# A change to a kernel

A Trainium2 kernel in Tile for eight cores. Each change is traced through the code before it is run; then its result is given, and at the end why.

## The inputs

From the reference program:

~~~python
D_MODEL = 2048
BATCH = 1
SEQ = 512
DEPTH = 1
FOX_HEAD_DIM = 128
FOX_WIDTH = D_MODEL // 2
FOX_HEADS = FOX_WIDTH // FOX_HEAD_DIM
RWKV_HEAD_DIM = 64
RWKV_WIDTH = D_MODEL // 2
RWKV_HEADS = RWKV_WIDTH // RWKV_HEAD_DIM
DECAY_LORA = max(32, int(round(D_MODEL ** 0.5 * 1.8 / 32)) * 32)
AAA_LORA = max(32, int(round(D_MODEL ** 0.5 * 1.8 / 32)) * 32)
Q_BLOCK = 128
RMS_EPS = 1e-6
GN_EPS = 64e-5
L2_EPS = 1e-12
FOX_SIZES = (FOX_WIDTH, FOX_WIDTH, FOX_WIDTH, FOX_WIDTH, FOX_HEADS)
RWKV_SIZES = (RWKV_WIDTH, RWKV_WIDTH, RWKV_WIDTH, RWKV_WIDTH, DECAY_LORA, AAA_LORA)
FOX_COLS = sum(FOX_SIZES)
RWKV_COLS = sum(RWKV_SIZES)
IN_COLS = FOX_COLS + RWKV_COLS + 2 * D_MODEL
kernel_name = "fox_rwkv7_gated_parallel_hybrid"
_drawn_inputs = setup_float32
def setup_float32(seed: int = 0) -> dict:
    key = jax.random.key(0)
    ks = jax.random.split(key, 20)
    n = jax.random.normal
    L, D = DEPTH, D_MODEL
    return {
        "x": n(ks[0], (BATCH, SEQ, D), jnp.float32),
        "norm_gain": 1.0 + 0.05 * n(ks[1], (L, D), jnp.float32),
        "w_in": n(ks[2], (L, D, IN_COLS), jnp.float32) * D ** -0.5,
        "fox_forget_bias": 3.0 + 0.5 * n(ks[3], (L, FOX_HEADS), jnp.float32),
        "rwkv_shift_mix": jax.random.uniform(ks[4], (L, RWKV_COLS), jnp.float32),
        "rwkv_w0": jax.random.uniform(ks[5], (L, RWKV_WIDTH), jnp.float32, -6.5, -1.5),
        "rwkv_w2": n(ks[6], (L, DECAY_LORA, RWKV_WIDTH), jnp.float32) * 0.5 * DECAY_LORA ** -0.5,
        "rwkv_a0": 0.1 * n(ks[7], (L, RWKV_WIDTH), jnp.float32),
        "rwkv_a2": n(ks[8], (L, AAA_LORA, RWKV_WIDTH), jnp.float32) * AAA_LORA ** -0.5,
        "rwkv_k_k": 0.85 + 0.05 * n(ks[9], (L, RWKV_WIDTH), jnp.float32),
        "rwkv_k_a": 1.0 + 0.05 * n(ks[10], (L, RWKV_WIDTH), jnp.float32),
        "rwkv_r_k": -0.04 + 0.02 * n(ks[11], (L, RWKV_HEADS, RWKV_HEAD_DIM), jnp.float32),
        "rwkv_ln_w": 1.0 + 0.05 * n(ks[12], (L, RWKV_WIDTH), jnp.float32),
        "rwkv_ln_b": 0.02 * n(ks[13], (L, RWKV_WIDTH), jnp.float32),
        "w_proj_fox": n(ks[14], (L, FOX_WIDTH, D), jnp.float32) * FOX_WIDTH ** -0.5,
        "w_proj_rwkv": n(ks[15], (L, RWKV_WIDTH, D), jnp.float32) * RWKV_WIDTH ** -0.5,
        "w_out": n(ks[16], (L, D, D), jnp.float32) * D ** -0.5,
        "final_norm_gain": 1.0 + 0.05 * n(ks[17], (D,), jnp.float32),
    }
def setup_float32(seed=0):
    import zlib
    import numpy as np
    out = dict(_drawn_inputs(seed))
    spreads = {}
    factors = {'rwkv_w2': 8.0,
     'rwkv_a0': 6.271,
     'rwkv_k_k': 4.531,
     'rwkv_k_a': 4.337,
     'rwkv_r_k': 4.888,
     'rwkv_ln_w': 4.73,
     'rwkv_ln_b': 8.0}
    for name, (base, spread) in spreads.items():
        noise = np.random.default_rng([zlib.crc32(name.encode()), seed]).standard_normal(out[name].shape)
        drawn = base * np.exp(spread * noise) if base else spread * noise
        out[name] = __import__('jax').numpy.asarray(drawn.astype(out[name].dtype))
    for name, factor in factors.items():
        out[name] = (out[name] * factor).astype(out[name].dtype)
    return out
def setup_inputs():
    return {k: jnp.asarray(v).astype(jnp.bfloat16) for k, v in setup_float32(0).items()}
~~~

## The kernel

This version passes the check below. Parts that the changes do not touch are left out, as marked.

~~~python
import math
from concourse import mybir
import concourse.bass as bass
BF = mybir.dt.bfloat16
F32 = mybir.dt.float32
ACT = mybir.ActivationFunctionType
ALU = mybir.AluOpType
AX = mybir.AxisListType
C8 = ("core_a", "core_b", "hbm")
GROUPS = [list(range(8))]
P = 128
T = 512
D = 2048
FOXW = 1024
RB = 4104
# ... lines 16 to 22 stand in the diff
        "fox_forget_bias": v,
        "rwkv_w0": v, "rwkv_a0": v, "rwkv_k_k": v, "rwkv_k_a": v,
        "rwkv_ln_w": v, "rwkv_ln_b": v,
        "rwkv_r_k": (None, C8, None),
        "rwkv_w2": (None, None, C8), "rwkv_a2": (None, None, C8),
        "w_proj_fox": (None, None, C8), "w_proj_rwkv": (None, None, C8),
        "w_out": (None, None, C8),
        "final_norm_gain": (C8,),
    }
def kernel(tc, ins, outs):
    nc = tc.nc
    V = nc.vector
    x = ins["x"][0]
    win = ins["w_in"][0]
    out = outs[0][0]
    spid = nc.sync.partition_id()
    with tc.sbuf_pool(name="const", bufs=1) as cp, tc.sbuf_pool(name="act", bufs=1) as ap, tc.sbuf_pool(name="tmp", bufs=2) as tp, \
            tc.psum_pool(name="pu", bufs=2) as pu, tc.psum_pool(name="pw", bufs=4) as pw, \
            tc.psum_pool(name="ph", bufs=1) as ph:
        def at(shape, dt, name):
            return ap.tile(list(shape), dt, name=name, tag=SHARE.get(name, name))
        def psu(shape=(P, 512), dt=F32):
            return pu.tile(list(shape), dt, name="u", tag="u")
        def psw(shape=(P, 512), dt=F32):
# ... lines 47 to 64 stand in the diff
        def send(dst, src, pat="R p f -> S p R f"):
            i = nsem[0]
            nsem[0] += 1
            inc = cc.remote_dma_broadcast_einops(dst, src, remote_sem=cc.sems[i], repeat=pat)
            cc.wait_inc(cc.sems[i], inc, acquire=[dst])
        chain = []
        def queued(inst, lag=2):
            if len(chain) >= lag:
                tc.add_manual_dep(inst.ins, chain[-lag].ins.name, dep, reason="bounded load queue")
            chain.append(inst)
        def wcols(t, col, n, dyn=None, pieces=1):
            for j in range(pieces):
                kk = 16 // pieces
                rows = win[j * kk * P:(j + 1) * kk * P]
                src = rows[:, bass.ds(spid * (n if dyn is None else dyn) + col, n)]
                with nc.allow_non_contiguous_dma(reason="narrow column slices"):
                    queued(nc.sync.dma_start(out=t[:, j * kk:(j + 1) * kk, :], in_=src.rearrange("(k p) c -> p k c", p=P)))
        w_fvf = at([P, 16, 154], BF, "w_fvf")
        wkr = at([P, 2, 16, P], BF, "w_kr")
        wvz = at([P, 2, 16, P], BF, "w_vz")
        w_k, w_r, w_v, w_zb = wkr[:, 0], wkr[:, 1], wvz[:, 0], wvz[:, 1]
        w_fq = at([P, 16, P], BF, "w_fq")
        w_fk = at([P, 16, P], BF, "w_fk")
        w_fz = at([P, 16, P], BF, "w_fz")
        w_ga = at([P, 16, 256], BF, "w_ga")
        w_gb = at([P, 16, 256], BF, "w_gb")
        wcols(w_fvf[:, :, 0:P], 2048, P)
        wcols(w_fvf[:, :, P:P + 1], 4096, 1)
# ... lines 93 to 134 stand in the diff
        xn = at([P, 1024], BF, "xn")
        ss = tp.tile([P, 1], F32, name="ss")
        nc.scalar.activation(xn[:], xh[:], ACT.Square, accum_out=ss[:])
        pss0 = psw((P, 1))
        nc.tensor.matmul(pss0[:], lhsT=pairm[:], rhs=ss[:], start=True, stop=True)
        ms = tp.tile([P, 1], F32, name="ms")
        nc.vector.tensor_scalar(out=ms[:], in0=pss0[:], scalar1=1.0 / D, scalar2=1e-6, op0=ALU.mult, op1=ALU.add)
        rs = tp.tile([P, 1], F32, name="rs")
        nc.gpsimd.tensor_tensor(out=rs[:], in0=ms[:], in1=mhalf[:, 0:1], op=ALU.pow)
        nc.vector.tensor_scalar(out=xn[:], in0=xh[:], scalar1=rs[:], scalar2=None, op0=ALU.mult)
        hs = at([P, 4, 2, 2, 64], BF, "hs")
        for g in range(4):
# ... lines 147 to 149 left out
            for j in range(2):
# ... lines 151 to 155 left out
                else:
                    for hf in range(2):
                        nc.scalar.activation(hs[:, g, j, hf], pt[:, j, 64 * hf:64 * hf + 64], ACT.Copy,
                                             scale=gc[:, kb + 8 * hf:kb + 8 * hf + 1])
# ... lines 160 to 165 left out
        nc.vector.tensor_copy(wkr[0:1, 1, 0, 0:1], hT[0:1, 0, 0, 0, 0:1])
        wcols(w_r, RB, P, pieces=2)
        wcols(w_v, RB + 2048, P, pieces=2)
        wcols(w_zb, RB + 3072, P, pieces=2)
        wcols(w_fq, 0, P, pieces=2)
        wcols(w_fk, 1024, P, pieces=2)
        wcols(w_fz, 3072, P, pieces=2)
        wcols(w_ga, GA, 256, pieces=2)
        wcols(w_gb, GB, 256, pieces=2)
        w_pfr = at([P, 2, 8, 256], BF, "w_pfr")
        w_pf, w_pr = w_pfr[:, 0], w_pfr[:, 1]
        queued(nc.sync.dma_start(out=w_pf, in_=ins["w_proj_fox"][0].rearrange("(k p) c -> p k c", p=P)))
# ... lines 178 to 244 stand in the diff
        nc.vector.tensor_scalar(out=kah[:, 0:1], in0=pc[:, 19:20], scalar1=0.5, scalar2=None, op0=ALU.mult)
        nc.vector.tensor_scalar(out=kah[:, 1:2], in0=pc[:, 19:20], scalar1=-0.5, scalar2=1.0, op0=ALU.mult, op1=ALU.add)
# ... lines 247 to 265 stand in the diff
                                           in1=t1[0:m, 0:512], op0=ALU.mult, op1=ALU.add)
            return o
        def bt(name, dt=BF, shape=(P, T)):
            return at(shape, dt, name)
        vx = bt("vx", shape=(P, 4, P))
        fl = bt("fl", F32, shape=(P, 4))
        lo = bt("lo", shape=(P, 4, 24))
        for t in range(4):
            ps = psw((P, 154))
            for i, q in enumerate(KORD):
                nc.tensor.matmul(ps[:, 0:153], lhsT=hrhs(q)[:, t * P:(t + 1) * P], rhs=w_fvf[:, kidx(q), 0:153],
                                 start=(i == 0), stop=False)
            nc.tensor.matmul(ps[:, 128:129], lhsT=ones_r[:], rhs=fb[:], start=False, stop=True)
# ... lines 279 to 292 stand in the diff
        nc.tensor.matmul(psd, lhsT=w2[:], rhs=thw[0:96, :], start=True, stop=True)
        sg = bt("sg", F32)
        nc.scalar.activation(sg[:], psd, ACT.Tanh, bias=w0h[:, 0:1], scale=0.5)
        ld = bt("ld", F32)
        V.tensor_scalar(out=ld, in0=sg[:], scalar1=-CDEC / 2, scalar2=-CDEC / 2, op0=ALU.mult, op1=ALU.add)
        cum = bt("cum", F32)
        V.tensor_tensor_scan(cum[:], rst[:].rearrange("p a b -> p (a b)"), ld, 0.0, ALU.mult, ALU.add)
        nc.scalar.activation(E[:, :, 1:65], cum[:].rearrange("p (a b) -> p a b", b=64), ACT.Exp)
        Em = bt("Em")
        nc.scalar.activation(Em[:], cum[:], ACT.Exp, scale=-1.0)
        ks = shifted(proj(w_k), 1, "k")
        kkr = bt("kkr")
        V.tensor_scalar(out=kkr[:], in0=ks[:], scalar1=pc[:, 18:19], scalar2=None, op0=ALU.mult)
        sq = bt("sq")
        nc.scalar.activation(sq[:], kkr[:], ACT.Square)
        pss = psw((P, 4, 2))
        for p in range(4):
            nc.tensor.matmul(pss[:, p, :], lhsT=sq[:, p * P:(p + 1) * P], rhs=bd[:, 0:P:64], start=True, stop=True)
        ssm = bt("ssm", F32, shape=(P, 4, 2))
        V.tensor_scalar(out=ssm[:], in0=pss[:], scalar1=1e-24, scalar2=None, op0=ALU.max)
        rnf = bt("rnf", F32, shape=(P, 4, 2))
        nc.gpsimd.tensor_tensor(out=rnf[:].rearrange("p a b -> p (a b)"), in0=ssm[:].rearrange("p a b -> p (a b)"),
                                in1=mhalf[:], op=ALU.pow)
        rnh = bt("rnh", BF, shape=(P, 4, 2, 64))
        V.tensor_copy(rnh[:], rnf[:].unsqueeze(3).to_broadcast([P, 4, 2, 64]))
        rn = psw((P, 4, P))
        for p in range(4):
# ... lines 320 to 326 stand in the diff
        nc.scalar.activation(tha[:], psa[:], ACT.Tanh, bias=w0h[:, 1:2], scale=0.5)
        av = bt("av")
        V.tensor_scalar(out=av[:], in0=tha[:], scalar1=0.5, scalar2=0.5, op0=ALU.mult, op1=ALU.add)
# ... lines 330 to 336 stand in the diff
            return t[:].rearrange("p (a b) -> p a b", b=64)
        WC = E[:, :, 64:65].to_broadcast([P, 8, 64])
        kt = bt("kt")
        V.tensor_tensor(out=c8(kt), in0=c8(kk), in1=E[:, :, 0:64], op=ALU.mult)
# ... lines 341 to 351 stand in the diff
        def gram(l, r, h):
            ps = psw((P, 4, P))
            for p in range(4):
                nc.tensor.matmul(ps[:, p, :], lhsT=l[64 * h:64 * h + 64, p * P:(p + 1) * P],
                                 rhs=r[64 * h:64 * h + 64, p * P:(p + 1) * P], start=True, stop=True)
            return ps
        def mb(m):
            return m.unsqueeze(1).to_broadcast([P, 4, P])
        idb = mb(ident[:])
        LT, Dm, DT = [], [], []
        GB1 = at([P, 4, 4, P], BF, "GB1")
        GB2 = at([P, 4, 4, P], BF, "GB2")
        for h in range(2):
# ... lines 365 to 375 left out
            V.tensor_tensor(out=dt_, in0=dt_, in1=idb, op=ALU.add)
            DT.append(dt_)
        for s in LEV:
            nb = 64 // s
            def half(t, j, p=None):
                if p is None:
                    return t.rearrange("q (n two s) -> q n two s", two=2, s=s)[:, :, j, :]
                return t[:, p * P:(p + 1) * P].rearrange("q (n two s) -> q n two s", two=2, s=s)[:, :, j, :]
            for h in range(2):
                fD = Dm[h].rearrange("q a b -> q (a b)")
                fDT = DT[h].rearrange("q a b -> q (a b)")
                X = xz[s, h]
# ... lines 388 to 395 stand in the diff
                        nc.tensor.matmul(ps[:, p], lhsT=DT[h][:, p, :], rhs=half(X[:], 0, p), start=True, stop=False)
                        nc.tensor.matmul(ps[:, p], lhsT=ident[:], rhs=half(fD, 0, p), start=False, stop=True)
                    nc.scalar.activation(half(fD, 0), ps[:].rearrange("q a n s -> q (a n) s"), ACT.Copy)
                ps = psw((P, 4, nb, s))
                for p in range(4):
                    nc.tensor.matmul(ps[:, p], lhsT=X[:, p * P:(p + 1) * P], rhs=half(fDT, 1, p), start=True, stop=False)
                    nc.tensor.matmul(ps[:, p], lhsT=ident[:], rhs=half(fDT, 1, p), start=False, stop=True)
                nc.scalar.activation(half(fDT, 1), ps[:].rearrange("q a n s -> q (a n) s"), ACT.Copy)
        vr = shifted(proj(w_v), 2, "v")
        KX = bt("KX", shape=(P, 4, 2, P))
        Vt = bt("Vt", shape=(P, 4, P))
        bht = bt("bht", shape=(P, 4, P))
        kht = bt("kht", shape=(P, 4, P))
        def ttr(src):
            ps = psw((P, 4, P), BF)
            for p in range(4):
                nc.tensor.transpose(ps[:, p, :], src[:, p * P:(p + 1) * P], ident[:])
            return ps
        ps = ttr(kt)
        nc.scalar.activation(KX[:, :, :, 0:64], ps[:].rearrange("q a (h k) -> q a h k", h=2), ACT.Copy)
        ps = ttr(bh)
        nc.scalar.activation(bht[:], ps[:], ACT.Copy)
        ps = ttr(kh)
        nc.scalar.activation(kht[:], ps[:], ACT.Copy)
        ps = ttr(vr)
        V.tensor_copy(Vt[:], ps[:])
        BmT, AbT, AkT = [], [], []
        for h in range(2):
# ... lines 424 to 430 stand in the diff
            for h in range(2):
                nc.tensor.matmul(ps[:, p, h, :], lhsT=BmT[h][:, p, :], rhs=Vt[:, p, 64 * h:64 * h + 64], start=True, stop=True)
        nc.scalar.activation(KX[:, :, :, 64:128], ps[:], ACT.Copy)
        nPQ = bt("nPQ", shape=(P, 4, 2, P))
        for h in range(2):
            ps = psw((P, 4, P))
            for p in range(4):
                nc.tensor.matmul(ps[:, p, :], lhsT=DT[h][:, p, :], rhs=KX[:, p, h, :], start=True, stop=True)
            if h == 0:
                nc.scalar.activation(nPQ[:, :, h, :], ps[:], ACT.Copy, scale=-1.0)
# ... lines 441 to 447 stand in the diff
            for h in range(2):
                po = slice(64 * h, 64 * h + 64)
                for p in range(4):
                    nc.tensor.matmul(hg[e][po, p * 64:(p + 1) * 64], lhsT=nPQ[rw, p, h, 0:64], rhs=bht[rw, p, po],
                                     start=(p == 0), stop=False, skip_group_check=True)
                for p in range(4):
                    o = hg[e][po, 256 + p * 64:256 + (p + 1) * 64]
                    nc.tensor.matmul(o, lhsT=kht[rw, p, po], rhs=Vt[rw, p, po], start=False, stop=False, skip_group_check=True)
                    nc.tensor.matmul(o, lhsT=bht[rw, p, po], rhs=nPQ[rw, p, h, 64:128], start=False, stop=(p == 3),
                                     skip_group_check=True)
            g4 = gtbd.rearrange("q (a two) k -> q a two k", two=2)[:, :, e, :]
            d4 = dW[:].rearrange("q (a two) k -> q a two k", two=2)[:, :, e, :]
            for h in range(2):
                po = slice(64 * h, 64 * h + 64)
                V.tensor_tensor(out=g4[po, :, po], in0=hg[e][po, 0:256].rearrange("q (a k) -> q a k", k=64),
                                in1=d4[po], op=ALU.add)
        ps = psw((P, 4, P))
        for h in range(2):
            for p in range(4):
                nc.tensor.matmul(ps[64 * h:64 * h + 64, p, :], lhsT=nPQ[:, p, h, 0:64], rhs=AbT[h][:, p, :],
# ... lines 468 to 473 stand in the diff
            for p in range(4):
                nc.tensor.matmul(Y[h][po, p * P:(p + 1) * P], lhsT=Vt[:, p, po], rhs=AkT[h][:, p, :],
# ... lines 476 to 481 stand in the diff
            o = hg[e][:, 256 + p * 64:256 + (p + 1) * 64]
            if c > 0:
                for h in range(2):
                    po = slice(64 * h, 64 * h + 64)
                    nc.tensor.matmul(Y[h][po, c * 64:(c + 1) * 64], lhsT=S[po, c, :], rhs=RhT[po, c * 64:(c + 1) * 64],
                                     start=False, stop=(c == 7), skip_group_check=True)
                if c < 7:
# ... lines 489 to 553 stand in the diff
        kT = bt("kT")
        ps = proj(w_fk)
        nc.scalar.activation(kT[:], ps[:], ACT.Copy)
        ps = proj(w_fz)
        fth = bt("fth")
        nc.scalar.activation(fth[:], ps[:], ACT.Tanh, scale=0.5)
        fzs = bt("fzs")
        V.scalar_tensor_tensor(out=fzs[:], in0=fth[:], scalar=1.0, in1=ps[:], op0=ALU.add, op1=ALU.mult)
        PT = [bt(f"PT{k}", shape=(P, 4 - k, P)) for k in range(4)]
        for i in range(4):
            n = (i + 1) * P
            ps = psw()
            nc.tensor.matmul(ps[:, 0:n], lhsT=qT[:, i * P:n], rhs=kT[:, 0:n], start=True, stop=False, skip_group_check=True)
            nc.tensor.matmul(ps[:, i * P:n], lhsT=ident[:], rhs=cneg[:], start=False, stop=True, skip_group_check=True)
            lg = tp.tile([P, T], F32, name="lg")
            V.tensor_add(lg[:, 0:n], ps[:, 0:n], cbn[:, 0:n])
            nm = tp.tile([P, 1], F32, name="nm")
            V.tensor_reduce(out=nm[:], in_=lg[:, 0:n], axis=AX.X, op=ALU.max, negate=True)
            pr = tp.tile([P, T], BF, name="pr")
            sm = tp.tile([P, 1], F32, name="sm")
# ... lines 574 to 580 stand in the diff
            for k in range(i + 1):
                nc.any.tensor_copy(PT[k][:, i - k, :], pst[:, k, :])
        po_ = psw()
        for k in range(4):
            nc.tensor.matmul(po_[:, k * P:T], lhsT=vx[:, k, :], rhs=PT[k][:], start=(k == 0), stop=(k == 3),
# ... lines 586 to 626 stand in the diff
            sq1 = tp.tile([P, 1], F32, name="sq1")
            nc.scalar.activation(jk[:], tt[:], ACT.Square, accum_out=sq1[:])
            V.tensor_mul(snd[:, 0:256], tt[:], fgb[:])
            V.tensor_copy(snd[:, 256:257], sq1[:])
            V.tensor_sub(snd[:, 257:258], sq1[:], snd[:, 256:257])
            rcv = rcvs[t]
            send(rcv, snd[:])
            s2 = tp.tile([P, 1], F32, name="s2")
            V.tensor_reduce(out=s2[:], in_=rcv[:, :, 256:258], axis=AX.XY, op=ALU.add)
            V.tensor_scalar(out=s2[:], in0=s2[:], scalar1=1.0 / D, scalar2=1e-6, op0=ALU.mult, op1=ALU.add)
            r2 = tp.tile([P, 1], F32, name="r2")
# ... lines 638 to 642 left out
~~~

## The check

Each version is built for the chip and then run in the instruction-level simulator with its race detector on. The run must end, and the outputs must be finite and agree with the reference within bounds. A version can fail by a data race, a semaphore race, a deadlock, NaN or inf, wrong values, a read of memory that it has not written, or a refusal by the build. The simulator fills memory that was never written with NaN and refuses most reads of bytes that still belong to an earlier tile. Tile gives a tile its slot at its first write; tiles of one tag take their slots in the order in which the code first writes them, while other ready work may be reordered; a deadlock over slots is found when the kernel is built.

## Change 1, to the kernel above

~~~diff
--- before.py
+++ after.py
@@ -16,7 +16,7 @@
 GA = 4104 + 4288
 GB = GA + 2048
 CDEC = math.exp(-0.5)
-SHARE = {'cbn': 'cum', 'qT': 'Em', 'kT': 'rnh', 'fth': 'kk', 'fzs': 'shk', 'yT': 'kkr', 'dW': 'kkr', 'ysq': 'sq', 'yn': 'b', 'y2': 'av', 'thz': 'thw', 'rk': 'fa', 'bv': 'tha', 'zw': 'shwd', 'bz': 'shad', 'm0': 'sq', 'm1': 'b', 've': 'sg', 'nPQ': 'sg', 'rstd': 'ld', 'yo0': 'w_fq', 'yo1': 'w_fk', 'yo2': 'w_fz', 'yo3': 'w_fvf', 'KX': 'xn', 'xs': 'xh', 'RhT': 'LT0', 'S': 'LT1', 'w_o': 'w_kr', 'w_pfr': 'w_vz'}
+SHARE = {'qT': 'Em', 'kT': 'rnh', 'fth': 'kk', 'fzs': 'shk', 'yT': 'kkr', 'dW': 'kkr', 'ysq': 'sq', 'yz': 'b', 'y2': 'av', 'thz': 'thw', 'rk': 'fa', 'bv': 'tha', 'zw': 'shwd', 'bz': 'shad', 'm0': 'sq', 'm1': 'b', 'nPQ': 'sg', 'yo0': 'w_fq', 'yo1': 'w_fk', 'yo2': 'w_fz', 'yo3': 'w_fvf', 'KX': 'xn', 'xs': 'xh', 'RhT': 'LT0', 'S': 'LT1', 'w_o': 'w_kr', 'w_pfr': 'w_vz'}
 def input_shard_spec():
     v = (None, C8)
     return {
@@ -47,18 +47,17 @@
             return pw.tile(list(shape), dt, name="w", tag="w")
         dep = mybir.DependencyInfo(mybir.DependencyClass.Sync, mybir.DependencyReason.DATA)
         prg = cp.tile([16, P], BF, name="prg")
-        nc.scalar.dma_start(out=prg[:], in_=ins["norm_gain"][0].rearrange("(k p) -> k p", p=P))
+        nc.sync.dma_start(out=prg[:], in_=ins["norm_gain"][0].rearrange("(k p) -> k p", p=P))
         xh = at([P, 1024], BF, "xh")
         for hf in range(2):
             nc.sync.dma_start(out=xh[64 * hf:64 * hf + 64, :], in_=x[bass.ds(spid * 64, 64), 1024 * hf:1024 * hf + 1024])
         hT = at([P, 4, 4, 8, 64], BF, "hT")
-        lor = [at([96, T], BF, f"lor{j}") for j in range(2)]
+        lor = at([96, 2, T], BF, "lor")
         oa_all = at([P, 8, T], BF, "oa_all")
-        ob_all = at([P, 8, T], BF, "ob_all")
+        ob_all = [at([P, 8, 256], BF, f"ob_all{j}") for j in range(2)]
         mall = [hT[:, 2 * j:2 * j + 2].rearrange("p a b c t -> p (a b c t)").rearrange("p (r f) -> p r f", r=8) for j in range(2)]
-        rcvs = [at([P, 8, 260], BF, f"rcv{t}")[:] for t in range(2)]
-        rcvs += [t[:].rearrange("p a b -> p (a b)")[:, 0:2080].rearrange("p (a b) -> p a b", b=260) for t in (oa_all, ob_all)]
-        shared = [hT[:], lor[0][:], lor[1][:], oa_all[:], ob_all[:], rcvs[0], rcvs[1]]
+        rcvs = [at([P, 8, 260], BF, f"rcv{t}")[:] for t in range(4)]
+        shared = [hT[:], lor[:], oa_all[:], ob_all[0][:], ob_all[1][:]] + rcvs
         cm = tc.collective(replica_groups=GROUPS, shared_outs=shared, sems=14)
         cc = cm.__enter__()
         nsem = [0]
@@ -93,42 +92,90 @@
         wcols(w_fvf[:, :, 129:141], RB + 4096, 12)
         wcols(w_fvf[:, :, 141:153], RB + 4192, 12)
         prm = cp.tile([16, P], BF, name="prm")
-        nc.vector.memset(prm[:], 0.0)
+        V.memset(prm[:], 0.0)
         mu = ins["rwkv_shift_mix"]
-        nc.scalar.dma_start(out=prm[11:13, 0:96], in_=mu[0, 4096:4288].rearrange("(a b) -> a b", b=96))
-        for j, n in enumerate(["rwkv_w0", "rwkv_a0", "rwkv_k_k", "rwkv_k_a"]):
-            nc.scalar.dma_start(out=prm[j:1 + j, :], in_=ins[n][0:1, :])
-        nc.sync.dma_start(out=prm[7:11, :],
-                          in_=mu[0, 0:4096].rearrange("(a c) -> a c", c=1024)[:, bass.ds(spid * P, P)])
-        nc.scalar.dma_start(out=prm[4:5, :], in_=ins["rwkv_r_k"].rearrange("o h n -> o (h n)"))
-        nc.scalar.dma_start(out=prm[5:6, :], in_=ins["rwkv_ln_w"][0:1, :])
-        nc.scalar.dma_start(out=prm[6:7, :], in_=ins["rwkv_ln_b"][0:1, :])
         w2 = at([96, P], BF, "w2")
         a2 = at([96, P], BF, "a2")
-        nc.scalar.dma_start(out=w2[:], in_=ins["rwkv_w2"][0])
-        nc.scalar.dma_start(out=a2[:], in_=ins["rwkv_a2"][0])
         fb = cp.tile([1, 1], BF, name="fb")
-        nc.scalar.dma_start(out=fb[:], in_=ins["fox_forget_bias"][0:1, :])
         fgb = cp.tile([P, 256], BF, name="fgb")
-        nc.scalar.dma_start(out=fgb[:], in_=ins["final_norm_gain"][:].partition_broadcast(P))
+        ld_ = nc.sync.dma_start
+        ld_(out=fb[:], in_=ins["fox_forget_bias"][0:1, :])
+        ld_(out=prm[11:13, 0:96], in_=mu[0, 4096:4288].rearrange("(a b) -> a b", b=96))
+        for j, n in enumerate(["rwkv_w0", "rwkv_a0", "rwkv_k_k", "rwkv_k_a"]):
+            ld_(out=prm[j:1 + j, :], in_=ins[n][0:1, :])
+        ld_(out=prm[7:11, :], in_=mu[0, 0:4096].rearrange("(a c) -> a c", c=1024)[:, bass.ds(spid * P, P)])
+        ld_(out=w2[:], in_=ins["rwkv_w2"][0])
+        ld_(out=a2[:], in_=ins["rwkv_a2"][0])
+        ld_(out=prm[4:5, :], in_=ins["rwkv_r_k"].rearrange("o h n -> o (h n)"))
+        ld_(out=prm[5:6, :], in_=ins["rwkv_ln_w"][0:1, :])
+        ld_(out=prm[6:7, :], in_=ins["rwkv_ln_b"][0:1, :])
         wcols(w_k, RB + 1024, P)
         ident = cp.tile([P, P], BF, name="ident")
         nc.gpsimd.memset(ident[:], 1.0)
         nc.gpsimd.affine_select(out=ident[:], in_=ident[:], pattern=[[-1, P]], compare_op=ALU.is_equal,
                                 fill=0.0, base=0, channel_multiplier=1)
         mhalf = cp.tile([P, 8], F32, name="mhalf")
-        nc.gpsimd.memset(mhalf[:], -0.5)
+        V.memset(mhalf[:], -0.5)
         ones_r = cp.tile([1, P], BF, name="ones_r")
-        nc.gpsimd.memset(ones_r[:], 1.0)
+        V.memset(ones_r[:], 1.0)
+        warm = tp.tile([P, 8], F32, name="warm")
+        nc.scalar.activation(warm[:], mhalf[:], ACT.Square)
         def sel(t, pattern, op, base, cm, fill=0.0):
             nc.gpsimd.affine_select(out=t, in_=t, pattern=pattern, compare_op=op, fill=fill, base=base,
                                     channel_multiplier=cm)
+        def ones(shape, name, v=1.0, dt=BF):
+            t = cp.tile(list(shape), dt, name=name)
+            V.memset(t[:], v)
+            return t
+        bd = ones([P, P], "bd")
+        sel(bd[:], [[-64, 2], [0, 64]], ALU.is_ge, 0, 1)
+        sel(bd[:], [[64, 2], [0, 64]], ALU.is_ge, 63, -1)
+        LEV = [2, 4, 8, 16, 32]
+        mx = {}
+        for s in LEV:
+            nb = 64 // s
+            m = ones([P, nb], f"mx{s}")
+            sel(m[:], [[-2 * s, nb]], ALU.is_ge, -s, 1)
+            sel(m[:], [[2 * s, nb]], ALU.is_ge, 2 * s - 1, -1)
+            mx[s] = m
+        m_ui = cp.tile([P, P], BF, name="m_ui")
+        V.tensor_copy(m_ui[:], bd[:])
+        sel(m_ui[:], [[1, P]], ALU.is_ge, 0, -1)
+        m_su = cp.tile([P, P], BF, name="m_su")
+        V.tensor_copy(m_su[:], bd[:])
+        sel(m_su[:], [[1, P]], ALU.is_gt, 0, -1)
+        m2 = ones([P, 64, 2], "m2", 0.0)
+        V.memset(m2[:, :, 0], -1.0)
+        sel(m2[:, :, 0], [[-2, 64]], ALU.is_equal, -1, 1)
+        m2t = ones([P, 64, 2], "m2t", 0.0)
+        V.memset(m2t[:, :, 1], 1.0)
+        sel(m2t[:, :, 1], [[-2, 64]], ALU.is_equal, 0, 1)
+        ut = ones([P, 4, P], "ut")
+        sel(ut[:, 0, :], [[1, P]], ALU.is_ge, 0, -1)
+        cneg = ones([P, P], "cneg", 0.0)
+        sel(cneg[:], [[-1, P]], ALU.is_ge, 0, 1, fill=-1e30)
+        bd64 = cp.tile([P, P], BF, name="bd64")
+        V.tensor_scalar(out=bd64[:], in0=bd[:], scalar1=1.0 / 64, scalar2=None, op0=ALU.mult)
+        cmat = cp.tile([P, P], BF, name="cmat")
+        V.tensor_sub(cmat[:], ident[:], bd64[:])
+        m_nsu = cp.tile([P, P], BF, name="m_nsu")
+        V.tensor_scalar(out=m_nsu[:], in0=m_su[:], scalar1=-1.0, scalar2=None, op0=ALU.mult)
+        rst = ones([P, 8, 64], "rst", 1.0, F32)
+        V.memset(rst[:, :, 0:1], 0.0)
+        i2 = cp.tile([P, 64], BF, name="i2")
+        V.tensor_copy(i2[0:64, :], ident[0:64, 0:64])
+        V.tensor_copy(i2[64:128, :], ident[64:128, 64:128])
+        xz = {(s, h): ones([P, 512], f"xz{s}_{h}", 0.0) for s in LEV for h in range(2)}
+        gtbd = ones([P, 8, P], "gtbd", 0.0)
+        E = at([P, 8, 65], BF, "E")
+        V.memset(E[:, :, 0:1], 1.0)
+        epsg = ones([P, 1], "epsg", 64e-5, F32)
         pgs = psw((P, 16), BF)
         nc.tensor.transpose(pgs[:], prg[:], ident[0:16, 0:16])
         gc = cp.tile([P, 16], F32, name="gc")
         nc.vector.tensor_copy(gc[:], pgs[:])
         pairm = cp.tile([P, P], F32, name="pairm")
-        nc.vector.memset(pairm[:], 0.0)
+        V.memset(pairm[:], 0.0)
         for i0 in range(2):
             for j0 in range(2):
                 nc.vector.tensor_copy(pairm[64 * i0:64 * i0 + 64, 64 * j0:64 * j0 + 64], ident[64 * i0:64 * i0 + 64, 64 * i0:64 * i0 + 64])
@@ -178,67 +225,13 @@
         queued(nc.sync.dma_start(out=w_pr, in_=ins["w_proj_rwkv"][0].rearrange("(k p) c -> p k c", p=P)))
         w_o = at([P, 16, 256], BF, "w_o")
         queued(nc.sync.dma_start(out=w_o[:], in_=ins["w_out"][0].rearrange("(k p) c -> p k c", p=P)))
+        ld_(out=fgb[:], in_=ins["final_norm_gain"][:].partition_broadcast(P))
         xs = at([P, 4, 256], BF, "xs")
         queued(nc.sync.dma_start(out=xs[:], in_=x[:, bass.ds(spid * 256, 256)].rearrange("(t p) c -> p t c", p=P)))
         pps = psw((P, 16), BF)
         nc.tensor.transpose(pps[:], prm[:], ident[0:16, 0:16])
         pc = cp.tile([P, 32], F32, name="pc")
         nc.vector.tensor_copy(pc[:, 16:32], pps[:])
-        bd = cp.tile([P, P], BF, name="bd")
-        nc.gpsimd.memset(bd, 1.0)
-        sel(bd, [[-64, 2], [0, 64]], ALU.is_ge, 0, 1)
-        sel(bd, [[64, 2], [0, 64]], ALU.is_ge, 63, -1)
-        bd64 = cp.tile([P, P], BF, name="bd64")
-        nc.vector.tensor_scalar(out=bd64[:], in0=bd, scalar1=1.0 / 64, scalar2=None, op0=ALU.mult)
-        cmat = cp.tile([P, P], BF, name="cmat")
-        nc.vector.tensor_sub(cmat[:], ident[:], bd64[:])
-        m_ui = cp.tile([P, P], BF, name="m_ui")
-        nc.gpsimd.tensor_copy(m_ui[:], bd)
-        sel(m_ui[:], [[1, P]], ALU.is_ge, 0, -1)
-        m_su = cp.tile([P, P], BF, name="m_su")
-        nc.gpsimd.tensor_copy(m_su[:], bd)
-        sel(m_su[:], [[1, P]], ALU.is_gt, 0, -1)
-        m_nsu = cp.tile([P, P], BF, name="m_nsu")
-        nc.gpsimd.tensor_scalar_mul(m_nsu[:], m_su[:], -1.0)
-        m2 = cp.tile([P, 64, 2], BF, name="m2")
-        nc.gpsimd.memset(m2[:], 0.0)
-        nc.gpsimd.memset(m2[:, :, 0], -1.0)
-        sel(m2[:, :, 0], [[-2, 64]], ALU.is_equal, -1, 1)
-        m2t = cp.tile([P, 64, 2], BF, name="m2t")
-        nc.gpsimd.memset(m2t[:], 0.0)
-        nc.gpsimd.memset(m2t[:, :, 1], 1.0)
-        sel(m2t[:, :, 1], [[-2, 64]], ALU.is_equal, 0, 1)
-        LEV = [2, 4, 8, 16, 32]
-        mx = {}
-        for s in LEV:
-            nb = 64 // s
-            m = cp.tile([P, 4, nb, s], BF, name=f"mx{s}")
-            nc.gpsimd.memset(m[:], 1.0)
-            sel(m[:], [[0, 4], [-2 * s, nb], [0, s]], ALU.is_ge, -s, 1)
-            sel(m[:], [[0, 4], [2 * s, nb], [0, s]], ALU.is_ge, 2 * s - 1, -1)
-            mx[s] = m
-        rst = cp.tile([P, 8, 64], F32, name="rst")
-        nc.gpsimd.memset(rst[:], 1.0)
-        nc.gpsimd.memset(rst[:, :, 0:1], 0.0)
-        i2 = cp.tile([P, 64], BF, name="i2")
-        nc.vector.tensor_copy(i2[0:64, :], ident[0:64, 0:64])
-        nc.vector.tensor_copy(i2[64:128, :], ident[64:128, 64:128])
-        xz = {}
-        for s in LEV:
-            for h in range(2):
-                t = cp.tile([P, 512], BF, name=f"xz{s}_{h}")
-                nc.gpsimd.memset(t[:], 0.0)
-                xz[s, h] = t
-        gtbd = cp.tile([P, 8, P], BF, name="gtbd")
-        nc.gpsimd.memset(gtbd, 0.0)
-        E = at([P, 8, 65], BF, "E")
-        nc.gpsimd.memset(E[:, :, 0:1], 1.0)
-        ut = cp.tile([P, 4, P], BF, name="ut")
-        nc.gpsimd.memset(ut[:], 1.0)
-        sel(ut[:, 0, :], [[1, P]], ALU.is_ge, 0, -1)
-        cneg = cp.tile([P, P], BF, name="cneg")
-        nc.gpsimd.memset(cneg[:], 0.0)
-        sel(cneg[:], [[-1, P]], ALU.is_ge, 0, 1, fill=-1e30)
         w0h = cp.tile([P, 2], F32, name="w0h")
         nc.vector.tensor_scalar(out=w0h[:], in0=pc[:, 16:18], scalar1=0.5, scalar2=None, op0=ALU.mult)
         kah = cp.tile([P, 2], F32, name="kah")
@@ -247,19 +240,15 @@
         omu = cp.tile([P, 6], F32, name="omu")
         nc.vector.tensor_scalar(out=omu[:], in0=pc[:, 23:29], scalar1=-1.0, scalar2=1.0, op0=ALU.mult, op1=ALU.add)
         rkbd = cp.tile([P, P], BF, name="rkbd")
-        nc.vector.tensor_scalar(out=rkbd, in0=bd, scalar1=pc[:, 20:21], scalar2=None, op0=ALU.mult)
-        eps6 = cp.tile([P, 1], F32, name="eps6")
-        nc.gpsimd.memset(eps6[:], 1e-6)
-        epsg = cp.tile([P, 1], F32, name="epsg")
-        nc.gpsimd.memset(epsg[:], 64e-5)
+        nc.vector.tensor_scalar(out=rkbd, in0=bd[:], scalar1=pc[:, 20:21], scalar2=None, op0=ALU.mult)
         def proj(w, m=P, c0=0):
             ps = psu()
             for i, q in enumerate(KORD):
                 nc.tensor.matmul(ps[0:m, :], lhsT=w[:, kidx(q), c0:c0 + m], rhs=hrhs(q), start=(i == 0), stop=(i == 15))
             return ps
         def shifted(ps, j, name, m=P, dt=BF):
-            t1 = tp.tile([P, 520], BF, name="t1")
-            nc.gpsimd.memset(t1[:, 0:1], 0.0)
+            t1 = tp.tile([P, 520], BF, name="t1", bufs=3)
+            V.memset(t1[:, 0:1], 0.0)
             nc.scalar.activation(t1[0:m, 1:513], ps[0:m, :], ACT.Identity, scale=pc[0:m, 23 + j:24 + j])
             o = at([P, T], dt, "sh" + name)
             nc.vector.scalar_tensor_tensor(out=o[0:m, :], in0=ps[0:m, :], scalar=omu[0:m, j:j + 1],
@@ -279,14 +268,38 @@
             V.tensor_copy(lo[:, t, :], ps[:, 129:153])
             nc.scalar.activation(vx[:, t, :], ps[:, 0:P], ACT.Copy)
             V.tensor_copy(fl[:, t:t + 1], ps[:, 128:129])
+        ls = at([12, 2, T], BF, "ls")
         for j in range(2):
             ps = psw((12, 4, P), BF)
             for t in range(4):
                 nc.tensor.transpose(ps[:, t, :], lo[:, t, 12 * j:12 * j + 12], ident[:])
-            ls = at([12, T], BF, f"ls{j}")
-            V.tensor_copy(ls[:], ps[:].rearrange("p a b -> p (a b)"))
-            send(lor[j][:], ls[:], "R p f -> S (R p) f")
-        wd = shifted(lor[0], 4, "wd", 96)
+            V.tensor_copy(ls[:, j], ps[:].rearrange("p a b -> p (a b)"))
+        send(lor[:].rearrange("p a b -> p (a b)"), ls[:].rearrange("p a b -> p (a b)"), "R p f -> S (R p) f")
+        fabs = bt("fabs", F32, shape=(P, 4))
+        nc.scalar.activation(fabs[:], fl[:], ACT.Abs)
+        fe = bt("fe", F32, shape=(P, 4))
+        nc.scalar.activation(fe[:], fabs[:], ACT.Exp, scale=-1.0)
+        fln = bt("fln", F32, shape=(P, 4))
+        nc.scalar.activation(fln[:], fe[:], ACT.Ln, bias=1.0)
+        lf = bt("lf", F32, shape=(P, 4))
+        V.scalar_tensor_tensor(out=lf[:], in0=fl[:], scalar=0.0, in1=fln[:], op0=ALU.min, op1=ALU.subtract)
+        lfs = [bt(f"lfs{j}", BF, shape=(P, 4)) for j in range(3)]
+        rem = bt("rem", F32, shape=(P, 4))
+        V.tensor_scalar(out=rem[:], in0=lf[:], scalar1=-1.0, scalar2=None, op0=ALU.mult)
+        for j in range(3):
+            V.tensor_copy(lfs[j][:], rem[:])
+            if j < 2:
+                V.tensor_sub(rem[:], rem[:], lfs[j][:])
+        pc_b = psw()
+        first = True
+        for bk in range(4):
+            for j in range(3):
+                nc.tensor.matmul(pc_b[:, bk * P:T], lhsT=lfs[j][:, bk:bk + 1].to_broadcast([P, P]),
+                                 rhs=ut[:, 0:4 - bk, :], start=first, stop=(bk == 3 and j == 2), skip_group_check=True)
+                first = False
+        cbn = bt("cbn", F32)
+        nc.scalar.activation(cbn[:], pc_b[:], ACT.Copy)
+        wd = shifted(lor[:, 0], 4, "wd", 96)
         thw = bt("thw")
         nc.scalar.activation(thw[0:96, :], wd[0:96, :], ACT.Tanh)
         psd = psw()
@@ -320,7 +333,7 @@
             nc.tensor.matmul(rn[:, p, :], lhsT=rnh[:, p].rearrange("p h k -> p (h k)"), rhs=ident[:], start=True, stop=True)
         kk = bt("kk")
         V.tensor_mul(kk[:], rn[:].rearrange("p a b -> p (a b)"), kkr[:])
-        ad = shifted(lor[1], 5, "ad", 96)
+        ad = shifted(lor[:, 1], 5, "ad", 96)
         psa = psw()
         nc.tensor.matmul(psa[:], lhsT=a2[:], rhs=ad[0:96, :], start=True, stop=True)
         tha = bt("tha")
@@ -330,7 +343,7 @@
         fa = bt("fa")
         V.tensor_scalar(out=fa[:], in0=tha[:], scalar1=kah[:, 0:1], scalar2=kah[:, 1:2], op0=ALU.mult, op1=ALU.add)
         kp = bt("kp")
-        V.tensor_mul(kp[:], ks[:], fa[:])
+        nc.gpsimd.tensor_mul(kp[:], ks[:], fa[:])
         b = bt("b")
         V.tensor_mul(b[:], kk[:], av[:])
         def c8(t):
@@ -341,11 +354,11 @@
         btl = bt("btl")
         V.tensor_mul(btl[:], b[:], Em[:])
         ktl = bt("ktl")
-        V.tensor_mul(ktl[:], kp[:], Em[:])
+        nc.gpsimd.tensor_mul(ktl[:], kp[:], Em[:])
         bh = bt("bh")
-        V.tensor_tensor(out=c8(bh), in0=c8(btl), in1=WC, op=ALU.mult)
+        nc.gpsimd.tensor_tensor(out=c8(bh), in0=c8(btl), in1=WC, op=ALU.mult)
         kh = bt("kh")
-        V.tensor_tensor(out=c8(kh), in0=c8(ktl), in1=WC, op=ALU.mult)
+        nc.gpsimd.tensor_tensor(out=c8(kh), in0=c8(ktl), in1=WC, op=ALU.mult)
         rr = shifted(proj(w_r), 0, "r")
         rt = bt("rt")
         V.tensor_tensor(out=c8(rt), in0=c8(rr), in1=E[:, :, 1:65], op=ALU.mult)
@@ -388,8 +401,8 @@
                 ps = psw((P, 4, nb, s))
                 for p in range(4):
                     nc.tensor.matmul(ps[:, p], lhsT=LT[h][:, p, :], rhs=half(fD, 0, p), start=True, stop=True)
-                V.tensor_tensor(out=half(X[:], 0), in0=ps[:].rearrange("q a n s -> q (a n) s"),
-                                in1=mx[s][:].rearrange("q a n s -> q (a n) s"), op=ALU.mult)
+                V.tensor_tensor(out=X[:].rearrange("q (a n two s) -> q a n two s", a=4, two=2, s=s)[:, :, :, 0, :], in0=ps[:],
+                                in1=mx[s][:].unsqueeze(1).unsqueeze(3).to_broadcast([P, 4, nb, s]), op=ALU.mult)
                 if s != LEV[-1]:
                     ps = psw((P, 4, nb, s))
                     for p in range(4):
@@ -424,7 +437,8 @@
             for jj, (lst, l, r, m, n) in enumerate( ((BmT, ktl, kt, m_su, "BmT"), (AbT, btl, rt, m_ui, "AbT"), (AkT, ktl, rt, m_ui, "AkT"))):
                 ps = gram(l, r, h)
                 t = GB1[:, 2 * h + jj] if jj < 2 else bt(f"{n}{h}", shape=(P, 4, P))[:]
-                V.tensor_tensor(out=t, in0=ps[:], in1=mb(m[:]), op=ALU.mult)
+                nc.scalar.activation(t, ps[:], ACT.Copy)
+                nc.gpsimd.tensor_tensor(out=t, in0=t, in1=mb(m[:]), op=ALU.mult)
                 lst.append(t)
         ps = psw((P, 4, 2, 64))
         for p in range(4):
@@ -441,7 +455,7 @@
             else:
                 V.tensor_scalar(out=nPQ[:, :, h, :], in0=ps[:], scalar1=-1.0, scalar2=None, op0=ALU.mult)
         dW = bt("dW", shape=(P, 8, 64))
-        V.tensor_tensor(out=dW[:], in0=i2[:].unsqueeze(1).to_broadcast([P, 8, 64]), in1=WC, op=ALU.mult)
+        nc.gpsimd.tensor_tensor(out=dW[:], in0=i2[:].unsqueeze(1).to_broadcast([P, 8, 64]), in1=WC, op=ALU.mult)
         hg = [ph.tile([P, 512], F32, name=f"hg{e}") for e in range(2)]
         for e in range(2):
             rw = slice(64 * e, 64 * e + 64)
@@ -468,6 +482,22 @@
                                  start=True, stop=True)
         RhT = bt("RhT")
         V.tensor_tensor(out=RhT[:], in0=ps[:].rearrange("q a b -> q (a b)"), in1=rt[:], op=ALU.add)
+        zs = shifted(proj(w_zb), 3, "z")
+        thz = bt("thz")
+        nc.scalar.activation(thz[:], zs[:], ACT.Tanh, scale=0.5)
+        zb = bt("zb")
+        V.tensor_scalar(out=thz[:], in0=thz[:], scalar1=0.5, scalar2=0.5, op0=ALU.mult, op1=ALU.add)
+        V.tensor_mul(zb[:], thz[:], zs[:])
+        rk = bt("rk")
+        nc.gpsimd.tensor_mul(rk[:], rr[:], kp[:])
+        psb = psw()
+        nc.tensor.matmul(psb[:], lhsT=rkbd, rhs=rk[:], start=True, stop=True)
+        bv = bt("bv")
+        V.tensor_mul(bv[:], psb[:], vr[:])
+        bz = bt("bz")
+        V.scalar_tensor_tensor(out=bz[:], in0=bv[:], scalar=pc[:, 22:23], in1=zb[:], op0=ALU.add, op1=ALU.mult)
+        zw = bt("zw")
+        V.tensor_scalar(out=zw[:], in0=zb[:], scalar1=pc[:, 21:22], scalar2=None, op0=ALU.mult)
         Y = [psw((P, 512)) for h in range(2)]
         for h in range(2):
             po = slice(64 * h, 64 * h + 64)
@@ -476,6 +506,35 @@
                                  start=(p == 0), stop=False, skip_group_check=True)
                 nc.tensor.matmul(Y[h][po, p * P:(p + 1) * P], lhsT=nPQ[:, p, h, 64:128], rhs=AbT[h][:, p, :],
                                  start=False, stop=False, skip_group_check=True)
+        yT = bt("yT")
+        yz = bt("yz")
+        ysq = bt("ysq")
+        y2 = bt("y2")
+        obT = bt("obT", shape=(P, 2, 256))
+        def groupnorm(hf):
+            tk = slice(256 * hf, 256 * hf + 256)
+            V.tensor_copy(yT[0:64, tk], Y[0][0:64, tk])
+            nc.scalar.activation(yT[64:128, tk], Y[1][64:128, tk], ACT.Copy)
+            pyc = psw((P, 256))
+            nc.tensor.matmul(pyc[:], lhsT=cmat[:], rhs=yT[:, tk], start=True, stop=True)
+            nc.scalar.activation(ysq[:, tk], pyc[:], ACT.Square)
+            V.tensor_mul(yz[:, tk], pyc[:], zw[:, tk])
+            pvar = psw((P, 2, 2))
+            for b_ in range(2):
+                nc.tensor.matmul(pvar[:, b_, :], lhsT=ysq[:, 256 * hf + 128 * b_:256 * hf + 128 * b_ + 128], rhs=bd64[:, 0:P:64],
+                                 start=True, stop=True)
+            ve = bt(f"ve{hf}", F32, (P, 4))
+            V.tensor_scalar(out=ve[:], in0=pvar[:].rearrange("p a b -> p (a b)"), scalar1=64e-5, scalar2=None, op0=ALU.add)
+            rsd = bt(f"rsd{hf}", F32, (P, 2, 2))
+            nc.gpsimd.tensor_tensor(out=rsd[:].rearrange("p a b -> p (a b)"), in0=ve[:], in1=mhalf[:, 0:4], op=ALU.pow)
+            rsb = bt(f"rsb{hf}", BF, (P, 2, 2, 64))
+            V.tensor_copy(rsb[:], rsd[:].unsqueeze(3).to_broadcast([P, 2, 2, 64]))
+            rnb = psw((P, 2, P))
+            for b_ in range(2):
+                nc.tensor.matmul(rnb[:, b_, :], lhsT=rsb[:, b_].rearrange("p h k -> p (h k)"), rhs=ident[:], start=True, stop=True)
+            V.tensor_mul(y2[:, tk], rnb[:].rearrange("p a b -> p (a b)"), yz[:, tk])
+            V.tensor_add(obT[:, hf], y2[:, tk], bz[:, tk])
+            send(ob_all[hf][:], obT[:, hf])
         S = bt("S", shape=(P, 8, 64))
         for c in range(8):
             p, e = c // 2, c % 2
@@ -489,65 +548,8 @@
                     nc.tensor.matmul(o, lhsT=gtbd[:, c, :], rhs=S[:, c, :], start=False, stop=True, skip_group_check=True)
             if c < 7:
                 V.tensor_copy(S[:, c + 1, :], o)
-        zs = shifted(proj(w_zb), 3, "z")
-        thz = bt("thz")
-        nc.scalar.activation(thz[:], zs[:], ACT.Tanh, scale=0.5)
-        zb = bt("zb")
-        V.tensor_scalar(out=thz[:], in0=thz[:], scalar1=0.5, scalar2=0.5, op0=ALU.mult, op1=ALU.add)
-        V.tensor_mul(zb[:], thz[:], zs[:])
-        rk = bt("rk")
-        V.tensor_mul(rk[:], rr[:], kp[:])
-        psb = psw()
-        nc.tensor.matmul(psb[:], lhsT=rkbd, rhs=rk[:], start=True, stop=True)
-        bv = bt("bv")
-        V.tensor_mul(bv[:], psb[:], vr[:])
-        bz = bt("bz")
-        V.scalar_tensor_tensor(out=bz[:], in0=bv[:], scalar=pc[:, 22:23], in1=zb[:], op0=ALU.add, op1=ALU.mult)
-        zw = bt("zw")
-        V.tensor_scalar(out=zw[:], in0=zb[:], scalar1=pc[:, 21:22], scalar2=None, op0=ALU.mult)
-        yT = bt("yT")
-        V.tensor_copy(yT[0:64, :], Y[0][0:64, :])
-        nc.scalar.activation(yT[64:128, :], Y[1][64:128, :], ACT.Copy)
-        pyc = psw()
-        nc.tensor.matmul(pyc[:], lhsT=cmat[:], rhs=yT[:], start=True, stop=True)
-        ysq = bt("ysq")
-        nc.scalar.activation(ysq[:], pyc[:], ACT.Square)
-        pvar = psw()
-        nc.tensor.matmul(pvar[:], lhsT=bd64[:], rhs=ysq[:], start=True, stop=True)
-        ve = bt("ve", F32)
-        nc.scalar.activation(ve[:], pvar[:], ACT.Sqrt, bias=epsg[:])
-        rstd = bt("rstd", F32)
-        V.reciprocal(rstd[:], ve[:])
-        yn = bt("yn")
-        V.tensor_mul(yn[:], pyc[:], rstd)
-        y2 = bt("y2")
-        V.tensor_mul(y2[:], yn[:], zw[:])
-        obT = bt("obT")
-        V.tensor_add(obT[:], y2[:], bz[:])
-        fabs = bt("fabs", F32, shape=(P, 4))
-        nc.scalar.activation(fabs[:], fl[:], ACT.Abs)
-        fe = bt("fe", F32, shape=(P, 4))
-        nc.scalar.activation(fe[:], fabs[:], ACT.Exp, scale=-1.0)
-        fln = bt("fln", F32, shape=(P, 4))
-        nc.scalar.activation(fln[:], fe[:], ACT.Ln, bias=1.0)
-        lf = bt("lf", F32, shape=(P, 4))
-        V.scalar_tensor_tensor(out=lf[:], in0=fl[:], scalar=0.0, in1=fln[:], op0=ALU.min, op1=ALU.subtract)
-        lfs = [bt(f"lfs{j}", BF, shape=(P, 4)) for j in range(3)]
-        rem = bt("rem", F32, shape=(P, 4))
-        V.tensor_scalar(out=rem[:], in0=lf[:], scalar1=-1.0, scalar2=None, op0=ALU.mult)
-        for j in range(3):
-            V.tensor_copy(lfs[j][:], rem[:])
-            if j < 2:
-                V.tensor_sub(rem[:], rem[:], lfs[j][:])
-        pc_b = psw()
-        first = True
-        for bk in range(4):
-            for j in range(3):
-                nc.tensor.matmul(pc_b[:, bk * P:T], lhsT=lfs[j][:, bk:bk + 1].to_broadcast([P, P]),
-                                 rhs=ut[:, 0:4 - bk, :], start=first, stop=(bk == 3 and j == 2), skip_group_check=True)
-                first = False
-        cbn = bt("cbn", F32)
-        nc.scalar.activation(cbn[:], pc_b[:], ACT.Copy)
+            if c in (3, 7):
+                groupnorm(c // 4)
         qT = bt("qT")
         ps = proj(w_fq)
         nc.scalar.activation(qT[:], ps[:], ACT.Copy, scale=P ** -0.5)
@@ -574,7 +576,7 @@
             nc.scalar.activation(pr[:, 0:n], lg[:, 0:n], ACT.Exp, bias=nm[:], accum_out=sm[:])
             rcp = tp.tile([P, 1], F32, name="rcp")
             V.reciprocal(rcp[:], sm[:])
-            V.tensor_scalar(out=pr[:, 0:n], in0=pr[:, 0:n], scalar1=rcp[:], scalar2=None, op0=ALU.mult)
+            nc.gpsimd.tensor_scalar(out=pr[:, 0:n], in0=pr[:, 0:n], scalar1=rcp[:], scalar2=None, op0=ALU.mult)
             pst = psw((P, 4, P), BF)
             for k in range(i + 1):
                 nc.tensor.transpose(pst[:, k, :], pr[:, k * P:(k + 1) * P], ident[:])
@@ -586,41 +588,45 @@
                              skip_group_check=True)
         oaT = bt("oaT")
         V.scalar_tensor_tensor(out=oaT[:], in0=po_[:], scalar=0.5, in1=fzs[:], op0=ALU.mult, op1=ALU.mult)
+        send(oa_all[:], oaT[:])
         sga, sgb = [], []
         for w, lst, n in ((w_ga, sga, "ga"), (w_gb, sgb, "gb")):
             for j in range(2):
                 ps = proj(w, P, j * P)
                 t = bt(f"{n}{j}")
                 nc.scalar.activation(t[:], ps[:], ACT.Tanh, scale=0.5)
-                V.tensor_scalar(out=t[:], in0=t[:], scalar1=0.5, scalar2=0.5, op0=ALU.mult, op1=ALU.add)
                 lst.append(t)
-        send(oa_all[:], oaT[:])
-        send(ob_all[:], obT[:])
         HT = 256
+        pms = {}
+        for hf in range(2):
+            for j in range(2):
+                ps = psw((P, 2, HT))
+                for k in range(8):
+                    nc.tensor.matmul(ps[:, 0, :], lhsT=w_pf[:, k, j * P:(j + 1) * P], rhs=oa_all[:, k, hf * HT:hf * HT + HT],
+                                     start=(k == 0), stop=(k == 7))
+                pms[hf, j] = ps
         for hf in range(2):
             tk = slice(hf * HT, hf * HT + HT)
             m = bt(f"m{hf}", shape=(P, 2, HT))
             for j in range(2):
-                ps = psw((P, 2, HT))
+                ps = pms[hf, j]
                 for k in range(8):
-                    nc.tensor.matmul(ps[:, 0, :], lhsT=w_pf[:, k, j * P:(j + 1) * P], rhs=oa_all[:, k, tk], start=(k == 0), stop=(k == 7))
-                for k in range(8):
-                    nc.tensor.matmul(ps[:, 1, :], lhsT=w_pr[:, k, j * P:(j + 1) * P], rhs=ob_all[:, k, tk], start=(k == 0), stop=(k == 7))
+                    nc.tensor.matmul(ps[:, 1, :], lhsT=w_pr[:, k, j * P:(j + 1) * P], rhs=ob_all[hf][:, k, :], start=(k == 0), stop=(k == 7))
                 t1 = tp.tile([P, HT], BF, name="mt1")
-                V.tensor_mul(t1[:], ps[:, 0, :], sga[j][:, tk])
+                V.scalar_tensor_tensor(out=t1[:], in0=sga[j][:, tk], scalar=1.0, in1=ps[:, 0, :], op0=ALU.add, op1=ALU.mult)
                 t2 = tp.tile([P, HT], BF, name="mt2")
-                V.tensor_mul(t2[:], ps[:, 1, :], sgb[j][:, tk])
+                V.scalar_tensor_tensor(out=t2[:], in0=sgb[j][:, tk], scalar=1.0, in1=ps[:, 1, :], op0=ALU.add, op1=ALU.mult)
                 V.tensor_add(m[:, j, :], t1[:], t2[:])
             send(mall[hf], m[:].rearrange("p a b -> p (a b)"))
         for t in range(4):
             hf, tc0 = t // 2, (t % 2) * P
-            ps = psw((P, 256))
+            ps = psu((P, 256))
             for c in range(8):
                 for j in range(2):
                     nc.tensor.matmul(ps[:], lhsT=mall[hf][:, c, j * HT + tc0:j * HT + tc0 + P], rhs=w_o[:, 2 * c + j, :],
                                      start=(j == 0 and c == 0), stop=(j == 1 and c == 7))
             tt = tp.tile([P, 256], F32, name="tt")
-            V.tensor_add(tt[:], ps[:], xs[:, t, :])
+            V.scalar_tensor_tensor(out=tt[:], in0=ps[:], scalar=0.5, in1=xs[:, t, :], op0=ALU.mult, op1=ALU.add)
             snd = at([P, 260], BF, f"snd{t}")
             jk = tp.tile([P, 256], BF, name="jk")
             nc.gpsimd.memset(snd[:, 258:260], 0.0)
~~~

### Trace

1. The diff in order, without judgement.
- `SHARE`: drops `cbn`, `yn`, `ve`, `rstd`; adds `yz`→`b`.
- Loads: the `nc.scalar` DMAs move to `nc.sync`; `fgb` goes behind `w_o`.
- `lor` becomes one [96,2,512] tile, `ob_all` two [P,8,256] tiles, `rcvs` four own tiles.
- Constants move early, mostly to VectorE; `mx[s]` shrinks to [P,nb]; `warm` appears.
- `t1` gets `bufs=3`. The two `lor` sends become one. The `fabs`…`cbn` block moves early.
- `kp`, `ktl`, `bh`, `kh`, `dW`, `rk`, the gram masks and the `pr` scaling go to GpSimd.
- The z path moves before `Y`; `groupnorm(hf)` runs at c=3 and c=7 and sends half of `obT`.
- `send(oa_all)` goes before the gates; `pms` holds four `w` tiles; the 0.5 moves into `tt`; the last loop uses `psu`.

2. Semaphores. `sems=14`. Printed sends before: `lor` 2, `oa_all` 1, `ob_all` 1, `mall` 2, receives 4, so 10. After: `lor` 1, `ob_all` 2, `oa_all` 1, `mall` 2, receives 4, again 10. The sends of hT lie in lines left out and are unchanged, so the largest index stays as it was.

3. Joined `lor` send. `ls` [12,2,512] flattens to [12,1024]; `S (R p) f` gives 8·12=96 rows of 1024, which is `lor` flattened. `lor[:, 0]` and `lor[:, 1]` are [96,512]; both `ls[:, j]` are written before the send. Shapes agree.

4. Masks. `sel(m[:], [[-2 * s, nb]], ALU.is_ge, -s, 1)` keeps p ≥ 2sn+s; the second keeps p ≤ 2sn+2s−1. For s=2, n=0: rows 2 and 3. For s=32, n=1: rows 96..127. The old mask did not vary in a or in s, so the broadcast to [P,4,nb,s] holds the same values. The output view with a=4 covers 4·nb·2·s=512. Three free dimensions fit a 3-D pattern. One operand is PSUM, one SBUF.

5. Moved constants. `LEV`, `bd`, `ident`, `ut`, `gtbd`, `xz` and `E[:, :, 0:1]` are all written before their first printed readers. `bd64`, `cmat`, `m_nsu` and `i2` follow `ident`, `bd` and `m_su`. `ut` precedes the early `pc_b` matmuls; `fl` is filled in the t loop just before. No moved read lacks a writer.

6. Sync queue. `w_pfr` takes the slot of `w_vz`, and `w_o` that of `w_kr`, so the loads chained by `queued` stop there until the four projections are done. Does one of these need something queued behind? `prm`, `w2`, `a2`, `fb` and all weights are issued ahead; behind in the code are `fgb` and `xs`, read only at the end. There is no cycle.

7. Tags. `b` is last read by `btl`, then `yz`, then `m1` after `groupnorm(1)`. `kkr` goes to `dW`, read in the e loop, then `yT`. `sq` is free before `ysq`; `m0` comes after pvar. `fa`→`rk` follows `kp`; `tha`→`bv` follows `av` and `fa`; `shwd`→`zw` follows the Tanh; `shad`→`bz` follows the a2 matmul. First writes keep code order, and in these tags every earlier tile has ended.

8. Slots of `w` (4). `Y[0]`, `Y[1]` hold two until c=7. At c=3: `pyc` third, `pvar` fourth, `rnb` fifth. `pyc` is released by the Square and by `yz`, neither of which needs `rnb`; slots come from a free pool, so `rnb` takes that one. At c=7 `pyc` is written after the last reads of `Y[0]` and `Y[1]`, so their two slots are free as well. The z path's projection uses `psu`; its `psb` takes a `w` slot before `Y` does and frees it at `bv`. Next, `pms` takes all four slots after `po_` is read; no `psw` follows, as the t loop became `psu`. The gates use tag `u`. No slot cycle.

9. Reading `Y` mid-group. At c=3 columns 0:256 have had their c=1,2,3 terms; c=4..7 write 256:512 only. The first matmul into each `Y[h]` uses `start=(p == 0)`, the rest do not clear. The Trainium skill's PSUM page allows a synchronised read of a partial sum in a group. PE writing columns 256+ against a copy of 0:256 shares a bank; Tile orders same-bank pairs of two engines. Closed.

10. Group norm values. `pvar[:, b_, :]` is tokens × heads, since `bd64[:, 0:P:64]` holds 1/64 per head. `ve` adds 64e-5, `pow` with `mhalf[:, 0:4]` gives the inverse root. `rnb` = `rsb` transposed by `ident`, [channel, token]. Every `rsb` element is written first. The factor is rounded to bf16, about 0.2 to 0.4 per cent, as the k normalisation already is with `rnh`. `y2` = rstd·yc·zw, as before.

11. GpSimd operands. `ks`, `fa`, `kp`, `Em`, `btl`, `E`, `i2`, `rr`, `pr`, `rcp`, `ve`: all SBUF. The gram path copies PSUM by ScalarE into `t` and masks in place. Does an unmasked gram overflow bf16? The decay per step is at least exp(−0.607), so 64 steps give at most about e^39, far below the bf16 limit. Finite.

12. Gates. (1+tanh)·x is twice sigmoid·x, in both `t1` and `t2`; `scalar=0.5` in `tt` undoes it. `pms` column block 0 is complete before block 1 starts with `start=True`; that clears bits, not data. `ob_all[hf][:, k, :]` matches the token half.

13. hT reuse across cores. `mall[hf]` lies in `hT`. `send(oa_all)` now precedes the gate projections, which read hT. Can a fast core write a slow core's hT? In the old text the oa DMA read only `oaT`, so its data dependences did not order it behind the gates either. The collective does have ready signals, though their code is not printed, and nothing shown says that they cover this. The receive tiles no longer alias anything, which removes a similar dependence.

14. Space. Growth: `rcv` 8320, `cbn` 2048, `t1` 1040, small tiles about 500, minus masks 2436: about 9.5 KB. Bytes per partition:
- weights, hT, exchange, xh, xn, hs, w2, a2: 108096
- constants: about 20550
- working tiles: about 64000
- `tmp`: about 14500

The sum is about 207150 against about 208 KiB. Padding of some forty small tiles adds about 1 KB. It fits narrowly; tiles in lines left out keep this inexact.

15. Weighing. No certain fault appears. Riskiest is the hT reuse of step 13, whose order across cores is not shown; then the narrow space sum. For the riskiest new local access, `groupnorm(0)` reading `Y`, `if c in (3, 7)` and the disjoint columns make the values final, and Tile orders the same-bank pairs. The forecast is that the version passes.

Verdict before the run: it passes the check (chance of passing: 73 in 100).

### Result

The version passed the check.

## Why change 1 passed

A near version deadlocked:

~~~text
concourse.bass_interp.DeadlockException: Deadlock detected!
Tile cum_494 (needed by I-495, InstTensorScalarPtr from kernel.py::312) is waiting for a slot of tag 'cum' (without tag= or offset=, a tile's tag is its name) of pool 'act' (bufs=1); all of that tag's slots are held by cbn_479.
Tile u_1332 (needed by I-1333, InstMatmult from kernel.py::247) is waiting for a slot of tag 'u' (without tag= or offset=, a tile's tag is its name) of pool 'pu' (bufs=2); all of that tag's slots are held by u_1185, u_1222.
Tile fth_1239 (needed by I-1240, InstActivation from kernel.py::561) is waiting for a slot of tag 'kk' of pool 'act' (bufs=1); all of that tag's slots are held by kk_541.
[cut]
~~~

From that version to this one:

~~~diff
--- before.py
+++ after.py
@@ -17,5 +17,5 @@
 GB = GA + 2048
 CDEC = math.exp(-0.5)
-SHARE = {'cbn': 'cum', 'qT': 'Em', 'kT': 'rnh', 'fth': 'kk', 'fzs': 'shk', 'yT': 'kkr', 'dW': 'kkr', 'ysq': 'sq', 'yz': 'b', 'y2': 'av', 'thz': 'thw', 'rk': 'fa', 'bv': 'tha', 'zw': 'shwd', 'bz': 'shad', 'm0': 'sq', 'm1': 'b', 'nPQ': 'sg', 'yo0': 'w_fq', 'yo1': 'w_fk', 'yo2': 'w_fz', 'yo3': 'w_fvf', 'KX': 'xn', 'xs': 'xh', 'RhT': 'LT0', 'S': 'LT1', 'w_o': 'w_kr', 'w_pfr': 'w_vz'}
+SHARE = {'qT': 'Em', 'kT': 'rnh', 'fth': 'kk', 'fzs': 'shk', 'yT': 'kkr', 'dW': 'kkr', 'ysq': 'sq', 'yz': 'b', 'y2': 'av', 'thz': 'thw', 'rk': 'fa', 'bv': 'tha', 'zw': 'shwd', 'bz': 'shad', 'm0': 'sq', 'm1': 'b', 'nPQ': 'sg', 'yo0': 'w_fq', 'yo1': 'w_fk', 'yo2': 'w_fz', 'yo3': 'w_fvf', 'KX': 'xn', 'xs': 'xh', 'RhT': 'LT0', 'S': 'LT1', 'w_o': 'w_kr', 'w_pfr': 'w_vz'}
 def input_shard_spec():
     v = (None, C8)
~~~

The easiest place to break was `cbn`. The change moves its first write, `nc.scalar.activation(cbn[:], pc_b[:], ACT.Copy)`, from after the scan chunks to before `cum` is first written, while its last reader stays in the attention loop: `V.tensor_add(lg[:, 0:n], ps[:, 0:n], cbn[:, 0:n])`. The new `SHARE` has no `'cbn': 'cum'`, so `cbn` owns a slot.

The near version differs only by that entry. Its message says `cum_494` waits for tag `cum`, held by `cbn_479`. Tile, as the check states, gives slots at first write in code order, and the message gives `bufs=1`. `cbn` can be released only after the `lg` adds. Those need `qT`, which has tag `Em` and must wait for `Em`'s readers, and `Em` is computed from `cum`. That closes the cycle. The waits of `u_1332` and `fth_1239` are likely consequences.

Before the change the same sharing was safe, because `cum` was written and read before `cbn` was first written.

The early block needs only `fl` and `ut`. `ut` is now written with the early constants and `fl` in the loop just before.

On a chip. No chip run of this version is shown, and a pass in the simulator leaves that open.

The trace in hindsight. No step decided it on the real risk. Step 1 lists the dropped `cbn` entry and step 14 counts 2048 bytes for it, but step 7 never asks what sharing with `cum` would now do.

Step 14 is false in "small tiles about 500": `rsb0` and `rsb1` are [P,2,2,64] in bf16, 512 bytes each, and `ve` and `rsd` add four times 16, so 1088 before `warm`. With it the growth is about 10 KB, not 9.5. Its total also rests on tiles in left-out lines. The pass shows that the space suffices.

Step 13 leaves the order across cores open; the pass shows no race reported there. Step 2 rests on left-out hT sends.

To carry over. When a tile's first write moves earlier in a one-slot tag while its last reader stays late, check whether the tag's other tile is now written second and whether that late reader depends on it.
